# A change to a kernel

A Trainium2 kernel in Tile for eight cores. Each change is traced through the code before it is run; then its result is given, and at the end why.

## The inputs

From the reference program:

~~~python
D_MODEL = 1024
BATCH = 1
SEQ = 512
DEPTH = 1
PLE_DIM = 256
HEAD_DIM = 64
BRANCH_WIDTH = D_MODEL // 2
N_BRANCHES = 3
NSA_HEADS = BRANCH_WIDTH // HEAD_DIM
NSA_KV_GROUPS = 2
NSA_HPG = NSA_HEADS // NSA_KV_GROUPS
NSA_KV_WIDTH = NSA_KV_GROUPS * HEAD_DIM
NSA_GATE_WIDTH = 3 * NSA_HEADS
CMP_BLOCK = 32
CMP_STRIDE = 16
CMP_HIDDEN = 2 * HEAD_DIM
SEL_BLOCK = 64
SEL_TOPK = 16
WINDOW = 512
Q_BLOCK = 128
SG_GROUPS = 8
SG_CHUNK = 128
RWKV_HEADS = BRANCH_WIDTH // HEAD_DIM
DECAY_LORA = 64
AAA_LORA = 64
RK_SHIFT_WIDTH = 3 * BRANCH_WIDTH + DECAY_LORA + AAA_LORA
IN_SIZES = (BRANCH_WIDTH, 6 * NSA_KV_WIDTH, NSA_GATE_WIDTH, BRANCH_WIDTH,
            BRANCH_WIDTH, BRANCH_WIDTH, BRANCH_WIDTH,
            RK_SHIFT_WIDTH, BRANCH_WIDTH, N_BRANCHES * D_MODEL)
N_IN = 7 * BRANCH_WIDTH + 6 * NSA_KV_WIDTH + NSA_GATE_WIDTH + RK_SHIFT_WIDTH + N_BRANCHES * D_MODEL
NORM_EPS = 1e-6
LN_EPS = 1e-5
GN_EPS = 64e-5
MASK_NEG = -1e30
FORCE_BONUS = 1e4
~~~

The reference program's inputs, by name, type and shape, before any split over the cores:

~~~text
x: bfloat16 [1, 512, 1024]
p: bfloat16 [1, 1, 512, 256]
norm_g: bfloat16 [1, 1024]
w_in: bfloat16 [1, 1024, 9112]
cmp_w1: bfloat16 [1, 2, 32, 64, 128]
cmp_w2: bfloat16 [1, 2, 128, 64]
cmp_pe: bfloat16 [1, 2, 32, 64]
sg_ln_g: bfloat16 [1, 512]
sg_ln_b: bfloat16 [1, 512]
sg_w: bfloat16 [1, 8, 128, 128]
sg_b: bfloat16 [1, 8, 128]
rk_mu: bfloat16 [1, 1664]
rk_w0: bfloat16 [1, 512]
rk_w2: bfloat16 [1, 64, 512]
rk_a0: bfloat16 [1, 512]
rk_a2: bfloat16 [1, 64, 512]
rk_kk: bfloat16 [1, 8, 64]
rk_ka: bfloat16 [1, 8, 64]
rk_rk: bfloat16 [1, 8, 64]
rk_lnx_g: bfloat16 [1, 512]
rk_lnx_b: bfloat16 [1, 512]
w_branch: bfloat16 [1, 3, 512, 1024]
w_o: bfloat16 [1, 1024, 1024]
ple_norm_g: bfloat16 [1, 1024]
w_ple_gate: bfloat16 [1, 1024, 1024]
w_ple_proj: bfloat16 [1, 256, 1024]
final_norm_g: bfloat16 [1024]
~~~

## The kernel

This version passes the check below. Parts that the changes do not touch are left out, as marked.

~~~python
import concourse.bass as bass
from concourse import mybir
from concourse.replica_groups import get_cc_xor_peer_info
AF = mybir.ActivationFunctionType
ALU = mybir.AluOpType
AX = mybir.AxisListType
BF = mybir.dt.bfloat16
F32 = mybir.dt.float32
I8 = mybir.dt.int8
U8 = mybir.dt.uint8
GROUP = [list(range(8))]
E_OFF = 38.8
HALF_RATE = 0.5 * 0.6065306597126334
def input_shard_spec():
    ax = ("core_a", "core_b", "hbm")
    return {
        "sg_w": (None, ax, None, None),
        "sg_b": (None, ax, None),
        "rk_kk": (None, ax, None),
        "rk_ka": (None, ax, None),
        "rk_rk": (None, ax, None),
        "rk_w0": (None, ax),
# ... lines 23 to 31 left out
def kernel(tc, ins, outs):
    nc = tc.nc
    V, S, T, G = nc.vector, nc.scalar, nc.tensor, nc.gpsimd
    out = outs[0]
    W = ins["w_in"][0].rearrange("(a p) c -> p a c", p=128)
    with tc.sbuf_pool(name="sb", bufs=1) as sb, tc.sbuf_pool(name="rot", bufs=2) as rot, tc.psum_pool(name="ps", bufs=8) as pp:
# ... lines 38 to 41 left out
        def sbt(name, shape, dt=BF):
            if name in share:
                return sb.tile(shape, dt, name=name, tag=share[name])
            return sb.tile(shape, dt, name=name)
        cnt = [0]
        def ps(shape, dt=F32):
            cnt[0] += 1
            return pp.tile(shape, dt, name=f"ps{cnt[0]}", tag="ps")
# ... lines 50 to 66 left out
        NB = 9
        vinB = sbt("vinB", [NB, 128])
        mu = ins["rk_mu"][0]
        def dup(src):
            return src.unsqueeze(0).broadcast_to([2, 64]).unsqueeze(0)
        def row(r):
            return vinB[r:r + 1, :].rearrange("a (d c) -> a d c", d=2)
# ... lines 74 to 79 left out
        def wload(dst, off, idx=None):
            nc.sync.dma_start(dst, W[:, :, bass.ds(off + (pid if idx is None else idx) * 64, 64)])
        wA = sbt("wA", [128, 8, 128])
        nc.sync.dma_start(wA[:], W[:, :, 4888:5016])
# ... lines 84 to 90 left out
        nc.sync.dma_start(row(8), dup(ins["rk_rk"][0, 0]))
        nc.sync.dma_start(lw2[0:64], ins["rk_w2"][0].unsqueeze(1).broadcast_to([64, 2, 64]))
        nc.sync.dma_start(lw2[64:128], ins["rk_a2"][0].unsqueeze(1).broadcast_to([64, 2, 64]))
        wR = sbt("wR", [128, 8, 64])
        wload(wR[:], 3352)
# ... lines 96 to 134 left out
        nc.sync.dma_start(wPP[:], ins["w_ple_proj"][0].rearrange("(a p) c -> p a c", p=128))
        wB = [sbt(f"wB{n}", [128, 4, 1024]) for n in range(3)]
        wO = sbt("wO", [128, 8, 1024])
        def pieces(dst, src, n):
            v = src.rearrange("(r p) c -> p r c", p=128)
            return [nc.sync.dma_start(dst[:, r:r + 1, :], v[:, r:r + 1, :]) for r in range(n)]
        def wbload(n):
            return pieces(wB[n], ins["w_branch"][0, n], 4)
        wbload(1)
        late_loads = wbload(2) + pieces(wO, ins["w_o"][0], 8) + wbload(0)
# ... lines 145 to 147 left out
        def behind(dma, inst):
            info = mybir.DependencyInfo(mybir.DependencyClass.Sync, mybir.DependencyReason.DATA)
            tc.add_manual_dep(dma.ins, inst.ins.name, info, reason="bulk load behind the statistics exchange")
# ... lines 151 to 203 left out
        def warm_pe(n, width=512):
            pw = ps([128, 512])
            for _ in range(n):
                T.matmul(pw[:, 0:width], zeros[:, 0:128], zeros[:, 0:width], start=True, stop=True)
        warm_pe(8)
        junk = [[rot.tile([128, 512], BF, name=f"junk{i}{e}", tag=f"junk{e}") for e in range(2)] for i in range(4)]
        for i in range(4):
            S.activation(junk[i][0][:], x_sb[:, i, 0:512], AF.Square, accum_out=ssum[:, i:i + 1])
        def combine(g):
            q = slice(2 * g, 2 * g + 2)
            V.scalar_tensor_tensor(ssum[:, q], ssum[:, q], 1.0 / 1024, ssb[:, q], ALU.mult, ALU.add)
            G.tensor_tensor(rstd[:, q], ssum[:, q], nhalf[:, 0:2], ALU.pow)
        def diags(g):
            for i in (2 * g, 2 * g + 1):
                V.tensor_scalar(diag[:, i, :], ident[:], rstd[:, i:i + 1], None, ALU.mult)
# ... lines 219 to 224 left out
        for g in range(2):
            for kk in range(4):
# ... lines 227 to 233 left out
                if kk % 2 == 0:
                    V.tensor_tensor(dst, ph[:], normg[:, 2 * kk:2 * kk + 2].unsqueeze(2).broadcast_to([128, 2, 256]), ALU.mult)
                    if g == 0 and kk == 0:
                        diags(1)
                else:
                    for e in range(2):
                        S.activation(dst[:, e, :], ph[:, e, :], AF.Copy, scale=normg[:, 2 * kk + e:2 * kk + e + 1])
# ... lines 241 to 246 left out
        V.tensor_scalar(omu[:], vec[:, 0:4], -1.0, 1.0, ALU.mult, ALU.add)
        hb = sbt("hb", [128, 2], F32)
        V.tensor_scalar(hb[:], vec[:, 4:6], 0.5, None, ALU.mult)
        gs = sbt("gs", [128, 2], F32)
        V.tensor_scalar(gs[:, 0:1], vec[:, 7:8], 0.5, None, ALU.mult)
        V.tensor_scalar(gs[0:64, 1:2], vec[0:64, 7:8], 0.5, None, ALU.mult)
        V.tensor_scalar(gs[64:128, 1:2], vec[64:128, 7:8], -0.5, 1.0, ALU.mult, ALU.add)
        def proj(pj, w, parts, lo=0, hi=8):
            m = min(w.shape[2], 128)
            for a in range(lo, hi):
                for o in range(0, parts, m):
                    T.matmul(pj[o:o + m, :], w[:, a, :], hT[:, a, :], start=a == 0, stop=a == 7, skip_group_check=True)
        def mix_a(name, col, pj, parts):
            tmp = rot.tile([128, 520], BF, name=name + "_t", tag="mixt")
            V.memset(tmp[0:parts, 7:8], 0.0)
            S.activation(tmp[0:parts, 8:520], pj[0:parts, :], AF.Copy, scale=vec[0:parts, col:col + 1])
            return tmp
        def mix_b(name, col, pj, tmp, parts):
            res = sbt(name, [128, 512])
            V.scalar_tensor_tensor(res[0:parts, :], pj[0:parts, :], omu[0:parts, col:col + 1], tmp[0:parts, 7:519], ALU.mult, ALU.add)
            return res
        def mm(dst, lhs, rhs):
            T.matmul(dst, lhs, rhs, start=True, stop=True)
        def rowb(i):
            return rows[:, i, :].unsqueeze(1).broadcast_to([128, 4, 64])
        tht = sbt("tht", [128, 4, 195], F32)
        sil = sbt("sil", [128, 4, 192])
        tv = sbt("tv", [128, 4, 128])
        vx = sbt("vx", [128, 4, 2, 66])
        G.memset(vx[:, :, :, 64:66], 1.0)
        hsil = sbt("hsil", [128, 4, 64])
        mgr = sbt("mgr", [128, 8, 192])
        y0 = sbt("y0", [128, 4, 64])
        y1 = sbt("y1", [128, 4, 64])
        yr = [sbt(f"yr{n}", [128, 9, 64]) for n in range(3)]
        ysend = [sbt(f"ysend{n}", [128, 8, 64]) for n in range(3)]
        def send(n):
            with tc.collective(replica_groups=GROUP, shared_outs=[yr[n][:]], sems=1) as cc:
                (recv,) = cc.sems
                inc = cc.remote_dma_broadcast_einops(yr[n][0:64, 1:9, :], ysend[n][0:64], remote_sem=recv, rearrange="R p S f -> S p R f")
                inc += cc.remote_dma_broadcast_einops(yr[n][64:128, 0:8, :], ysend[n][64:128], remote_sem=recv, rearrange="R p S f -> S p R f")
                cc.wait_inc(recv, inc, acquire=[yr[n][:]])
        def turn(n, y):
            p = ps([128, 4, 128], BF)
            for i in range(4):
                for h in range(2):
                    T.transpose(p[h * 64:(h + 1) * 64, i, :], y[:, i, :], ident[:])
            S.copy(ysend[n][:].rearrange("p (a s) f -> p a (s f)", s=2), p[:])
        def bft(name):
            return sbt(name, [128, 8, 64])
        tl = {}
        mgv = mgr[:].rearrange("p r (m f) -> p (r m) f", m=3)
        def tail_x():
            pxo = ps([128, 8, 64], BF)
            for j in range(8):
                T.transpose(pxo[:, j, :], xo_in[:, j * 128:(j + 1) * 128], ident[0:64, 0:64])
            tl["xoT"] = bft("xoT")
            S.copy(tl["xoT"][:], pxo[:])
            ppt = ps([128, 4, 64], BF)
            for k in range(2):
                T.transpose(ppt[:, k, :], p_in[:, k * 128:(k + 1) * 128], ident[0:64, 0:64])
            T.transpose(ppt[:, 2, 0:8], vinC[:], ident[0:8, 0:8])
            tl["pT"] = sbt("pT", [128, 2, 64])
            V.tensor_copy(tl["pT"][:], ppt[:, 0:2, :])
            tl["vecC"] = sbt("vecC", [128, 8], F32)
            V.tensor_copy(tl["vecC"][:], ppt[:, 2, 0:8])
            ps2 = tl["pairsum"] = sbt("pairsum", [128, 2, 64], F32)
            for h in range(2):
                G.tensor_tensor(ps2[:, h, :], identf[:, 0:64], identf[:, 64:128], ALU.add)
        def tail_ple():
            ppp = ps([128, 512])
            for k in range(2):
                for h in range(2):
                    T.matmul(ppp[h * 64:(h + 1) * 64, :], tl["pT"][:, k, :], wPP[:, k, h * 512:(h + 1) * 512], start=k == 0, stop=k == 1, skip_group_check=True)
            tl["ple"] = sbt("ple", [128, 512])
            S.copy(tl["ple"][:], ppp[:])
        def pX_init():
            tl["pX"] = [ps([128, 4, 64]) for h in range(2)]
            for h in range(2):
                T.matmul(tl["pX"][h][:], twoI[:], tl["xoT"][:, 4 * h:4 * h + 4, :], start=True, stop=False, skip_group_check=True)
        def zmm(n, h):
            if h == 0 or n != 1:
                tl["z", n] = ps([128, 8, 64])
            for j in range(4 * h, 4 * h + 4):
                for r in range(4):
                    T.matmul(tl["z", n][:, j, :], wB[n][:, r, j * 128:(j + 1) * 128], yr[n][:, 2 * r + 1, :], start=r == 0, stop=r == 3)
        def zgate(n, h):
            if h == 0:
                tl["t", n] = bft(f"t{n}")
            q = slice(4 * h, 4 * h + 4)
            V.scalar_tensor_tensor(tl["t", n][:, q], mgv[:, 8 * n + 4 * h:8 * n + 4 * h + 4, :], 1.0, tl["z", n][:, q], ALU.add, ALU.mult)
        def omm(n, h, last=False):
            for j in range(8):
                for k in range(4 * h, 4 * h + 4):
                    T.matmul(tl["pX"][j // 4][:, j % 4, :], wO[:, k, j * 128:(j + 1) * 128], tl["t", n][:, k, :], start=False, stop=last and k == 7, skip_group_check=True)
        def background():
            stats = sbt("stats", [128, 4, 6], F32)
            gates = sbt("gates", [128, 4, 3], F32)
            mv_st = sbt("mv_st", [128, 4, 2], F32)
            st_all = sbt("st_all", [128, 8, 8], F32)
            def tok_evac(i, pt):
                V.bn_stats(stats[:, i, :], pt[:, 64:128])
                S.activation(tht[:, i, :], pt[:, 256:451], AF.Tanh, scale=0.5)
                V.bn_aggr(mv_st[:, i, :], stats[:, i, :])
                S.copy(tv[:, i, :], pt[:, 0:128])
                V.scalar_tensor_tensor(sil[:, i, :], tht[:, i, 0:192], 1.0, pt[:, 256:448], ALU.add, ALU.mult)
                return S.copy(vx[:, i, :, 0:64], pt[:, 128:256].rearrange("p (b f) -> p b f", b=2))
            prev = None
            for i in range(4):
                pt = ps([128, 452])
                for h in range(4):
                    for a in range(2 * h, 2 * h + 2):
                        T.matmul(pt[:, 0:451], hT[:, a, i * 128:(i + 1) * 128], wT[:, a, 0:451], start=a == 0, stop=a == 7)
                    if h == 1 and prev is not None:
                        tok_evac(i - 1, prev)
                    yield
                prev = pt
            ppe = ps([128, 32], BF)
            for v in range(2):
                T.transpose(ppe[v * 64:(v + 1) * 64, :], pe_in[:, v, :], ident[0:32, 0:32])
            pc = ps([128, 512])
            proj(pc, wC, 128, 0, 2)
            yield
            proj(pc, wC, 128, 2, 4)
            ev = tok_evac(3, prev)
            for d in late_loads:
                behind(d, ev)
            ms_loc = sbt("ms_loc", [128, 4], F32)
            G.tensor_tensor(ms_loc[:], mv_st[:, :, 0], mv_st[:, :, 0], ALU.mult)
            G.tensor_tensor(mv_st[:, :, 1], mv_st[:, :, 1], ms_loc[:], ALU.add)
            with tc.collective(replica_groups=GROUP, shared_outs=[st_all[:]], sems=1) as cc:
                (recv,) = cc.sems
                inc = cc.remote_dma_broadcast_einops(st_all[:], mv_st[:].rearrange("p a b -> p (a b)"), remote_sem=recv, repeat="R p f -> S p R f")
                cc.wait_inc(recv, inc, acquire=[st_all[:]])
            V.tensor_scalar(hsil[:], sil[:, :, 128:192], 0.5, None, ALU.mult)
            usg = sbt("usg", [128, 4, 64])
            V.scalar_tensor_tensor(usg[:], tv[:, :, 0:64], 0.5, sil[:, :, 64:128], ALU.mult, ALU.mult)
            V.tensor_scalar(gates[:], tht[:, :, 192:195], 0.25, 0.25, ALU.mult, ALU.add)
            peT = sbt("peT", [128, 2, 16])
            V.tensor_copy(peT[:].rearrange("p a b -> p (a b)"), ppe[:])
            yield
            proj(pc, wC, 128, 4, 6)
            yield
            proj(pc, wC, 128, 6, 8)
            yield
            sgm_w = sbt("sgm_w", [128, 128])
            G.affine_select(sgm_w[:], sgw[:], [[-1, 128]], ALU.is_ge, 0.0, base=0, channel_multiplier=1)
            pk = ps([128, 512])
            proj(pk, wS, 128, 0, 2)
            yield
            proj(pk, wS, 128, 2, 4)
            yield
            kcv = sbt("kcv", [128, 32, 16])
            S.copy(kcv[:].rearrange("p a b -> p (a b)"), pc[:])
            kpe = sbt("kpe", [128, 2, 32, 16])
            for o in range(2):
                V.tensor_tensor(kpe[:, o], kcv[:], peT[:, o, :].unsqueeze(1).broadcast_to([128, 32, 16]), ALU.add)
            proj(pk, wS, 128, 4, 6)
            yield
            proj(pk, wS, 128, 6, 8)
            pwt = ps([128, 130], BF)
            T.transpose(pwt[:, 0:128], sgm_w[:], ident[:])
            T.transpose(pwt[:, 128:129], sgb_in[:], ident[0:1, 0:1])
            yield
            phs = [ps([128, 32]) for v in range(2)]
            for l in range(16):
                for v in range(2):
                    lo, hi = v * 64, (v + 1) * 64
                    T.matmul(phs[v][:, 0:31], w1[lo:hi, l, :], kpe[lo:hi, 0, 0:31, l], start=l == 0, stop=False, skip_group_check=True)
            sgwT = sbt("sgwT", [128, 128])
            S.copy(sgwT[:], pwt[:, 0:128])
            sgb = sbt("sgb", [128, 1], F32)
            V.tensor_copy(sgb[:], pwt[:, 128:129])
# ... lines 420 to 431 left out
            def score(b, i):
                lo, hi = b * 64, (b + 1) * 64
                n = (i + 1) * 128
                sc = sc_t[b, i] = ps([128, 512])
                T.matmul(sc[:, 0:n], qT[lo:hi, i * 128:(i + 1) * 128], kT[lo:hi, 0:n], start=True, stop=False, skip_group_check=True)
                T.matmul(sc[:, n - 128:n], ident[:], mask_neg[:], start=False, stop=True, skip_group_check=True)
            def smax(b, i):
                V.reduce_max(mx[:, b, i:i + 1], sc_t[b, i][:, 0:(i + 1) * 128], axis=AX.X)
                V.tensor_scalar(nmx[:, b, i:i + 1], mx[:, b, i:i + 1], -0.125, None, ALU.mult)
            def expo(b, i):
                n = (i + 1) * 128
                pr = pr_t[b, i] = rot.tile([128, 512], BF, name=f"pr{b}{i}", tag="pr")
                S.activation(pr[:, 0:n], sc_t[b, i][:, 0:n], AF.Exp, bias=nmx[:, b, i:i + 1], scale=0.125)
            def trans(b, i):
                ptr = ps([128, 4, 128], BF)
                for k in range(i + 1):
                    T.transpose(ptr[:, k, :], pr_t[b, i][:, k * 128:(k + 1) * 128], ident[:])
                prT = prT_t[b, i] = rot.tile([128, 4, 128], BF, name=f"prT{b}{i}", tag="prT")
                if (b + i) % 2 == 0 or (b, i) == (1, 0):
                    S.copy(prT[:, 0:i + 1, :], ptr[:, 0:i + 1, :])
                else:
                    V.tensor_copy(prT[:, 0:i + 1, :], ptr[:, 0:i + 1, :])
            def av(b, i):
                if pos[b] is None or (b, i) == (1, 0):
                    pos[b] = ps([128, 4, 66])
                for k in range(i + 1):
                    T.matmul(pos[b][:, i, 0:65], prT_t[b, i][:, k, :], vx[:, k, b, 0:65], start=k == 0, stop=k == i)
            mg = sbt("mg", [128, 8, 3, 64])
            pms = {}
            def mg_mm(m, h):
                if h == 0:
                    pms[m] = ps([128, 512])
                for a in range(4 * h, 4 * h + 4):
                    T.matmul(pms[m][:], wM[:, a, m * 128:(m + 1) * 128], hT[:, a, :], start=a == 0, stop=a == 7)
            def mg_ev(m):
                S.activation(mg[:, :, m, :], pms[m][:].rearrange("p (s f) -> p s f", s=8), AF.Tanh, scale=0.5)
            gsil = sbt("gsil", [128, 4, 64])
            G.tensor_tensor(gsil[:], sil[:, :, 0:64], gates[:, :, 2:3].broadcast_to([128, 4, 64]), ALU.mult)
            vn = sbt("vn", [128, 4, 64])
            mean = sbt("mean", [128, 4], F32)
            srs = sbt("srs", [128, 4], F32)
            def sg_stats():
                sums = sbt("sums", [128, 4, 2], F32)
                V.tensor_reduce(sums[:].rearrange("p a b -> p (a b)"), st_all[:].rearrange("p r f -> p f r"), axis=AX.X, op=ALU.add)
                var = sbt("var", [128, 4], F32)
                V.tensor_scalar(mean[:], sums[:, :, 0], 0.125, None, ALU.mult)
                mm2 = sbt("mm2", [128, 4], F32)
                V.tensor_tensor(mm2[:], mean[:], mean[:], ALU.mult)
                V.scalar_tensor_tensor(var[:], sums[:, :, 1], 0.125, mm2[:], ALU.mult, ALU.subtract)
                V.tensor_scalar(var[:], var[:], 0.0, 1e-5, ALU.max, ALU.add)
                G.tensor_tensor(srs[:], var[:], nhalf[:, 0:4], ALU.pow)
            def sg_norm():
                for i in range(4):
                    V.tensor_scalar(vn[:, i, :], tv[:, i, 64:128], mean[:, i:i + 1], srs[:, i:i + 1], ALU.subtract, ALU.mult)
                V.tensor_tensor(vn[:], vn[:], rowb(0), ALU.mult)
                V.tensor_tensor(vn[:], vn[:], rowb(1), ALU.add)
            hids = []
            def cmp_a():
                for v in range(2):
                    hth = sbt(f"hth{v}", [128, 31], F32)
                    S.activation(hth[:], phs[v][:, 0:31], AF.Tanh, scale=0.5)
                    hh = sbt(f"hh{v}", [128, 31], F32)
                    V.scalar_tensor_tensor(hh[:], hth[:], 1.0, phs[v][:, 0:31], ALU.add, ALU.mult)
                    hid = sbt(f"hid{v}", [128, 31])
                    V.tensor_scalar(hid[:], hh[:], 0.5, None, ALU.mult)
                    hids.append(hid)
            kv = {}
            def cmp_b():
                pkc = ps([64, 128])
                mm(pkc[:, 0:31], w2c[:, 0, :], hids[0][:])
                mm(pkc[0:31, 64:128], hids[1][:], w2c[:, 1, :])
                kcmp = kv["k"] = sbt("kcmp", [64, 31])
                V.tensor_copy(kcmp[:], pkc[:, 0:31])
                vcmp = kv["v"] = sbt("vcmp", [31, 64])
                V.tensor_copy(vcmp[:], pkc[0:31, 64:128])
            rsum = sbt("rsum", [128, 3, 4], F32)
            def cmp_c():
                psc = ps([128, 4, 32])
                for i in range(4):
                    mm(psc[:, i, 0:31], qT[0:64, i * 128:(i + 1) * 128], kv["k"][:])
                scm = sbt("scm", [128, 4, 31], F32)
                V.tensor_tensor(scm[:], psc[:, :, 0:31], cmp_neg[:, :, 0:31], ALU.add)
                cmx = sbt("cmx", [128, 4], F32)
                V.reduce_max(cmx[:], scm[:], axis=AX.X)
                V.tensor_tensor(scm[:], scm[:], cmx[:].unsqueeze(2).broadcast_to([128, 4, 31]), ALU.subtract)
                pcx = kv["p"] = sbt("pcx", [128, 4, 31], F32)
                S.activation(pcx[:], scm[:], AF.Exp, scale=0.125)
            def cmp_d():
                V.reduce_sum(rsum[:, 0, :], kv["p"][:], axis=AX.X)
                pcb = kv["pb"] = sbt("pcb", [128, 4, 31])
                G.tensor_tensor(pcb[:], kv["p"][:], cmp_ok[:, :, 0:31], ALU.mult)
            def cmp_e():
                pct = ps([31, 4, 128], BF)
                for i in range(4):
                    T.transpose(pct[:, i, :], kv["pb"][:, i, :], ident[:])
                pcT = kv["pT"] = sbt("pcT", [31, 4, 128])
                S.copy(pcT[:], pct[:])
            def cmp_f():
                poc = kv["o"] = ps([128, 4, 64])
                for i in range(4):
                    mm(poc[:, i, :], kv["pT"][:, i, :], kv["v"][:])
            def sg_out():
                pmx = kv["mx"] = ps([128, 4, 64])
                mm(pmx[:], sgwT[:], vn[:])
            def sg_out2():
                V.scalar_tensor_tensor(y1[:], kv["mx"][:], sgb[:], usg[:], ALU.add, ALU.mult)
            oc = sbt("oc", [128, 4, 64])
            rinv = sbt("rinv", [128, 3, 4], F32)
            o0 = sbt("o0", [128, 2, 4, 64])
            def rb(b):
                return rinv[:, b, :].unsqueeze(2).broadcast_to([128, 4, 64])
            def cmp_g():
                V.reciprocal(rinv[:, 0, :], rsum[:, 0, :])
                V.reciprocal(rinv[:, 1, :], pos[0][:, :, 64])
                V.tensor_tensor(rinv[:, 0:2, :], rinv[:, 0:2, :], gates[:, :, 0:2].rearrange("p a b -> p b a"), ALU.mult)
                V.tensor_tensor(oc[:], kv["o"][:], rb(0), ALU.mult)
            def sel_out():
                V.tensor_tensor(o0[:, 0], pos[0][:, :, 0:64], rb(1), ALU.mult)
                V.tensor_tensor(oc[:], oc[:], o0[:, 0], ALU.add)
                V.tensor_tensor(o0[:, 0], oc[:], sil[:, :, 0:64], ALU.mult)
            def win_out(lo, hi):
                q = slice(lo, hi)
                V.reciprocal(rinv[:, 2, q], pos[1][:, q, 64])
                for i in range(lo, hi):
                    V.scalar_tensor_tensor(o0[:, 1, i], pos[1][:, i, 0:64], rinv[:, 2, i:i + 1], gsil[:, i, :], ALU.mult, ALU.mult)
                V.tensor_tensor(y0[:, q], o0[:, 0, q], o0[:, 1, q], ALU.add)
            def turn0(lo, hi):
                if lo > 0:
                    kv["t"] = ps([128, 4, 128], BF)
                p = kv["t"]
                for i in range(lo, hi):
                    for h in range(2):
                        T.transpose(p[h * 64:(h + 1) * 64, i, :], y0[:, i, :], ident[:])
                o = ysend[0][:].rearrange("p (a s) f -> p a (s f)", s=2)
                V.tensor_copy(o[:, lo:hi], p[:, lo:hi])
            order = [(b, 3 - i) for b in range(2) for i in range(4)]
            def send_mg():
                mg_ev(2)
                with tc.collective(replica_groups=GROUP, shared_outs=[mgr[:]], sems=1) as cc:
                    (recv,) = cc.sems
                    inc = cc.remote_dma_broadcast_einops(mgr[:], mg[:].rearrange("p s m f -> p s (m f)"), remote_sem=recv, rearrange="R p S f -> S p R f")
                    cc.wait_inc(recv, inc, acquire=[mgr[:]])
            def MG(m, h):
                return lambda: mg_mm(m, h)
            extra = {0: [MG(0, 0), cmp_a, sg_stats], 1: [MG(0, 1), cmp_b, sg_norm], 2: [MG(1, 0), lambda: mg_ev(0), sg_out, cmp_c],
                     3: [MG(1, 1), sg_out2, cmp_d], 4: [MG(2, 0), lambda: mg_ev(1), lambda: turn(1, y1), lambda: send(1), cmp_e], 5: [MG(2, 1), send_mg, cmp_f],
                     6: [tail_x], 7: [tail_ple, cmp_g, sel_out], 8: [lambda: zmm(1, 0), lambda: zmm(1, 1)],
                     9: [lambda: zmm(2, 0), lambda: win_out(1, 4), lambda: zgate(1, 0), lambda: zgate(2, 0)],
                     10: [lambda: turn0(1, 4), lambda: win_out(0, 1), lambda: zmm(2, 1), lambda: turn0(0, 1)]}
            for t in range(11):
                if t == 1:
                    smax(*order[0])
                if t < 8:
                    score(*order[t])
                    if t > 0:
                        smax(*order[t])
                if 0 <= t - 1 < 8:
                    expo(*order[t - 1])
                if 0 <= t - 2 < 8:
                    trans(*order[t - 2])
                for f in extra[t][:t < 10]:
                    f()
                if 0 <= t - 3 < 8:
                    av(*order[t - 3])
                for f in extra[t][t < 10:]:
                    f()
                yield
            send(0)
            pX_init()
            for h in range(2):
                q = slice(4 * h, 4 * h + 4)
                if h == 1:
                    zgate(1, 1)
                    zgate(2, 1)
                V.tensor_tensor(tl["t", 1][:, q], tl["t", 1][:, q], tl["t", 2][:, q], ALU.add)
                omm(1, h)
            yield
        bgen = background()
        def bg(n=1):
            for _ in range(n):
                next(bgen, None)
        pj = ps([128, 512])
        proj(pj, wA, 128)
        tmp = mix_a("mA", 0, pj, 128)
        mA = mix_b("mA", 0, pj, tmp, 128)
        pj = ps([128, 512])
        proj(pj, wK, 128)
        thl = sbt("thl", [64, 512])
        S.activation(thl[:], mA[0:64, :], AF.Tanh)
        tmp = mix_a("mK", 1, pj, 128)
        mK = mix_b("mK", 1, pj, tmp, 128)
        pW = ps([128, 512])
        mm(pW[:], lw2[0:64].rearrange("p d c -> p (d c)"), thl[:])
        pA = ps([128, 512])
        mm(pA[:], lw2[64:128].rearrange("p d c -> p (d c)"), mA[64:128, :])
        thw = sbt("thw", [128, 512], F32)
        S.activation(thw[:], pW[:], AF.Tanh, bias=hb[:, 0:1], scale=0.5)
        tha = sbt("tha", [128, 512])
        S.activation(tha[:], pA[:], AF.Tanh, bias=hb[:, 1:2], scale=0.5)
        pjV = ps([128, 512])
        proj(pjV, wV, 128)
        ksq = sbt("ksq", [64, 512])
        S.activation(ksq[:], mK[0:64, :], AF.Square, scale=vec[0:64, 6:7])
        pn = ps([128, 4])
        for c in range(4):
            mm(pn[:, c:c + 1], ksq[:, c * 128:(c + 1) * 128], ones[0:64, 0:1])
        cs = sbt("cs", [128, 4, 128], F32)
        e3 = sbt("e3", [128, 4, 128])
        eT = sbt("eT", [64, 4], F32)
        def scan(c):
            V.tensor_tensor_scan(cs[:, c, :], onesf[:], thw[:, c * 128:(c + 1) * 128], 0.0, ALU.add, ALU.add)
        def exps(g):
            q = slice(2 * g, 2 * g + 2)
            S.activation(e3[:, q], cs[:, q], AF.Exp, bias=cst[:, 1:2], scale=HALF_RATE)
            S.activation(e2[:, q, 2:130], cs[:, q], AF.Exp, bias=cst[:, 0:1], scale=-HALF_RATE)
        Kk = sbt("Kk", [128, 512])
        V.tensor_scalar(Kk[:], mK[:], vec[:, 6:7], None, ALU.mult)
        scan(0)
        scan(1)
        exps(0)
        n2 = sbt("n2", [128, 4], F32)
        V.tensor_scalar(n2[:], pn[:], 1e-24, None, ALU.max)
        V.reciprocal(n2[:], n2[:])
        pjR = ps([128, 512])
        proj(pjR, wR, 128, 0, 4)
        pnb = ps([64, 512])
        for c in range(4):
            mm(pnb[:, c * 128:(c + 1) * 128], n2[:, c:c + 1].broadcast_to([128, 64]), identf[:])
        proj(pjR, wR, 128, 4, 8)
        scan(2)
        scan(3)
        exps(1)
        Gm = sbt("Gm", [128, 512])
        V.tensor_scalar(Gm[:], tha[:], gs[:, 0:1], gs[:, 1:2], ALU.mult, ALU.add)
        KN = sbt("KN", [128, 512])
        G.tensor_copy(KN[64:128, :], mK[64:128, :])
        V.scalar_tensor_tensor(KN[0:64, :], mK[0:64, :], -1.0, pnb[:], ALU.mult, ALU.mult)
        Fm = sbt("Fm", [128, 512])
        V.tensor_tensor(Fm[:], Gm[:], KN[:], ALU.mult)
        BK = sbt("BK", [128, 4, 128])
        AR = sbt("AR", [128, 4, 2, 128])
        F4 = Fm[:].rearrange("p (c t) -> p c t", c=4)
        K4 = Kk[:].rearrange("p (c t) -> p c t", c=4)
        for g in range(2):
            q = slice(2 * g, 2 * g + 2)
            V.tensor_tensor(BK[:, q], F4[:, q], e3[:, q], ALU.mult)
            V.tensor_tensor(AR[:, q, 0, :], K4[:, q], e2[:, q, 1:129], ALU.mult)
        S.activation(eT[:], cs[0:64, :, 127], AF.Exp, scale=-HALF_RATE)
        tmpV = mix_a("mV", 3, pjV, 64)
        tmpR = mix_a("mR", 2, pjR, 128)
        def gt(name, w=128):
            return [sbt(f"{name}{g}", [128, 2, w]) for g in range(2)]
        RHS, Loff, LakT, A1T, A2T, A3T, TT = (gt(n) for n in ("RHS", "Loff", "LakT", "A1T", "A2T", "A3T", "TT"))
        L8, X0, X1, X2, WU, N4T = (gt(n) for n in ("L8", "X0", "X1", "X2", "WU", "N4T"))
        L2 = [sbt(f"L2{g}", [128, 2, 2, 128]) for g in range(2)]
        L4 = [sbt(f"L4{g}", [128, 2, 2, 128]) for g in range(2)]
        N1, N2 = {}, {}
        BKT = sbt("BKT", [128, 4, 128])
        VT = sbt("VT", [128, 4, 64])
        Lraw = gt("Lraw")
        Lakraw = gt("Lakraw")
        idb2 = ident[:].unsqueeze(1).broadcast_to([128, 2, 128])
        mu8 = masks[:].bitcast(U8)
        GR = range(2)
        def front(g):
# ... lines 697 to 700 left out
            for c in range(2):
                mm(pL[:, 1, c, :], AR[0:64, 2 * g + c, 0, :], BK[0:64, 2 * g + c, :])
            V.copy_predicated(LTd[:, q], mu8[:, 0, :].unsqueeze(1).broadcast_to([128, 2, 128]), pL[:, 0])
            V.copy_predicated(Ld[:, q], mu8[:, 1, :].unsqueeze(1).broadcast_to([128, 2, 128]), pL[:, 1])
            S.copy(Lraw[g][:], pL[:, 1])
            G.tensor_tensor(A1T[g][:], LTd[:, q], idb2, ALU.add)
            for c in range(2):
                G.affine_select(Loff[g][:, c, :], Lraw[g][:, c, :], [[-16, 8], [0, 16]], ALU.is_ge, 0.0, base=-16, channel_multiplier=1)
        def s1(g):
            p = ps([128, 2, 2, 128])
            for c in range(2):
                cc = 2 * g + c
                mm(p[:, 0, c, :], LTd[:, cc, :], Ld[:, cc, :])
                mm(p[:, 1, c, :], Ld[:, cc, :], LTd[:, cc, :])
            S.copy(L2[g][:], p[:])
        def s2(g):
            p = ps([128, 2, 2, 128])
            for c in range(2):
                mm(p[:, 0, c, :], L2[g][:, 1, c, :], L2[g][:, 0, c, :])
                mm(p[:, 1, c, :], L2[g][:, 0, c, :], L2[g][:, 1, c, :])
            S.copy(L4[g][:], p[:])
            p = ps([128, 2, 128])
            for c in range(2):
                mm(p[:, c, :], L2[g][:, 0, c, :], A1T[g][:, c, :])
            V.tensor_tensor(A2T[g][:], p[:], A1T[g][:], ALU.add)
        def s3(g):
            p = ps([128, 2, 2, 128])
            for c in range(2):
                mm(p[:, 0, c, :], L4[g][:, 1, c, :], L4[g][:, 0, c, :])
                mm(p[:, 1, c, :], L4[g][:, 0, c, :], A2T[g][:, c, :])
            S.copy(L8[g][:], p[:, 0])
            V.tensor_tensor(A3T[g][:], p[:, 1], A2T[g][:], ALU.add)
        def s4(g):
            p = ps([128, 2, 128])
            for c in range(2):
                mm(p[:, c, :], L8[g][:, c, :], A3T[g][:, c, :])
            V.tensor_tensor(TT[g][:], p[:], A3T[g][:], ALU.add)
        def s5(g):
            p = ps([128, 2, 2, 128])
            for c in range(2):
                mm(p[:, 0, c, :], TT[g][:, c, :], Loff[g][:, c, :])
                mm(p[:, 1, c, :], Loff[g][:, c, :], TT[g][:, c, :])
            N1[g] = sbt(f"N1{g}", [128, 2, 2, 128])
            S.copy(N1[g][:], p[:])
            p = ps([128, 2, 128])
            for c in range(2):
                mm(p[:, c, :], TT[g][:, c, :], RHS[g][:, c, :])
            V.tensor_copy(X0[g][:], p[:])
        def s6(g):
            p = ps([128, 2, 2, 128])
            for c in range(2):
                mm(p[:, 0, c, :], N1[g][:, 1, c, :], N1[g][:, 0, c, :])
                mm(p[:, 1, c, :], N1[g][:, 0, c, :], N1[g][:, 1, c, :])
            N2[g] = sbt(f"N2{g}", [128, 2, 2, 128])
            S.copy(N2[g][:], p[:])
            p = ps([128, 2, 128])
            for c in range(2):
                mm(p[:, c, :], N1[g][:, 1, c, :], X0[g][:, c, :])
            V.tensor_tensor(X1[g][:], p[:], X0[g][:], ALU.add)
        def s7(g):
            p = ps([128, 2, 2, 128])
            for c in range(2):
                mm(p[:, 0, c, :], N2[g][:, 0, c, :], N2[g][:, 1, c, :])
                mm(p[:, 1, c, :], N2[g][:, 1, c, :], X1[g][:, c, :])
            S.copy(N4T[g][:], p[:, 0])
            V.tensor_tensor(X2[g][:], p[:, 1], X1[g][:], ALU.add)
        def s8(g):
            p = ps([128, 2, 128])
            for c in range(2):
                mm(p[:, c, :], N4T[g][:, c, :], X2[g][:, c, :])
            V.tensor_tensor(WU[g][:], p[:], X2[g][:], ALU.add)
# ... lines 772 to 775 left out
        def bonus_0():
            G.tensor_scalar(rkk[64:128, :], Fm[64:128, :], vec[64:128, 8:9], None, ALU.mult)
            G.tensor_tensor(rkk[64:128, :], rkk[64:128, :], mR[64:128, :], ALU.mult)
        def bonus_a():
            pbo = ps([128, 4])
            for c in range(4):
                mm(pbo[:, c:c + 1], rkk[64:128, c * 128:(c + 1) * 128], ones[64:128, 0:1])
            V.tensor_copy(bon[:], pbo[:])
        def bonus_b():
            G.tensor_tensor(ymul[:], hsil[:], rowb(2), ALU.mult)
            G.tensor_tensor(yadd[:], VT[:], bon[:].unsqueeze(2).broadcast_to([128, 4, 64]), ALU.mult)
            G.tensor_tensor(yadd[:], yadd[:], rowb(3), ALU.add)
            G.tensor_tensor(yadd[:], yadd[:], hsil[:], ALU.mult)
        bg(3)
        for g in GR:
            front(g)
        bg(3)
        for g in GR:
            s1(g)
        mV = mix_b("mV", 3, pjV, tmpV, 64)
        qT = sbt("qT", [128, 512])
        S.copy(qT[64:128, :], pjV[64:128, :])
        S.copy(qT[0:64, :], pjV[64:128, :])
        pbt = ps([128, 4, 128], BF)
        for c in range(4):
            T.transpose(pbt[:, c, :], BK[:, c, :], ident[:])
        bg(3)
        for g in GR:
            s2(g)
        mR = mix_b("mR", 2, pjR, tmpR, 128)
        S.copy(BKT[:], pbt[:])
        pav = ps([128, 2, 4, 64], BF)
        for c in range(4):
            T.transpose(pav[:, 0, c, :], AR[0:64, c, 0, :], ident[0:64, 0:64])
            T.transpose(pav[:, 1, c, :], mV[0:64, c * 128:(c + 1) * 128], ident[0:64, 0:64])
        for g in GR:
            pak = ps([128, 2, 128])
            for c in range(2):
                mm(pak[:, c, :], BK[64:128, 2 * g + c, :], AR[64:128, 2 * g + c, 0, :])
            S.copy(Lakraw[g][:], pak[:])
            G.affine_select(LakT[g][:], Lakraw[g][:], [[0, 2], [1, 128]], ALU.is_gt, 0.0, base=0, channel_multiplier=-1)
        bonus_0()
        bg(3)
        for g in GR:
            s3(g)
        V.tensor_copy(VT[:], pav[:, 1])
        for g in GR:
            V.tensor_copy(RHS[g][:, :, 0:64], pav[:, 0, 2 * g:2 * g + 2, :])
        V.tensor_tensor(AR[:, :, 1, :], mR[:].rearrange("p (c t) -> p c t", c=4), e2[:, :, 2:130], ALU.mult)
        bg(3)
        for g in GR:
            s4(g)
        for g in GR:
            plv = ps([128, 2, 64])
            for c in range(2):
                mm(plv[:, c, :], LakT[g][:, c, :], VT[:, 2 * g + c, :])
            S.copy(RHS[g][:, :, 64:128], plv[:])
        bg(3)
        for g in GR:
            s5(g)
        MrbT, MrkT, Mraw = gt("MrbT"), gt("MrkT"), [sbt(f"Mraw{g}", [128, 2, 2, 128]) for g in range(2)]
        bg(3)
        for g in GR:
            s6(g)
        for g in GR:
            for h in range(2):
                prm = ps([128, 2, 128])
                for c in range(2):
                    mm(prm[:, c, :], BK[h * 64:(h + 1) * 64, 2 * g + c, :], AR[h * 64:(h + 1) * 64, 2 * g + c, 1, :])
                S.copy(Mraw[g][:, h], prm[:])
            G.affine_select(MrbT[g][:], Mraw[g][:, 0], [[0, 2], [1, 128]], ALU.is_ge, 0.0, base=0, channel_multiplier=-1)
            G.affine_select(MrkT[g][:], Mraw[g][:, 1], [[0, 2], [1, 128]], ALU.is_ge, 0.0, base=0, channel_multiplier=-1)
        for g in GR:
            s7(g)
        bonus_a()
        bonus_b()
        bg(3)
        for g in GR:
            s8(g)
        bg(3)
        pC = ps([64, 4, 64])
        T.matmul(pC[:], zeros[:, 0:64], zeros[:, 0:256], start=True, stop=False, skip_group_check=True)
        pY = ps([128, 4, 64])
        T.matmul(pY[:], zeros[:, 0:128], zeros[:, 0:256], start=True, stop=False, skip_group_check=True)
        for c in range(4):
            T.matmul(pY[:, c, :], MrkT[c // 2][:, c % 2, :], VT[:, c, :], start=False, stop=False, skip_group_check=True)
        for c in range(3):
            T.matmul(pC[:, c, :], BKT[:, c, 64:128], VT[:, c, :], start=False, stop=False, skip_group_check=True)
        GT = sbt("GT", [64, 4, 64], F32)
        RwT = [sbt(f"RwT{g}", [64, 2, 128]) for g in GR]
        idf64 = identf[0:64, 0:64].unsqueeze(1)
        for g in GR:
            n = 2 - g
            pGR = ps([64, 512])
            pG = pGR[:, 0:128].rearrange("p (a b) -> p a b", a=2)
            pRw = pGR[:, 256:512].rearrange("p (a b) -> p a b", a=2)
            for c in range(n):
                mm(pG[:, c, :], WU[g][:, c, 0:64], BKT[:, 2 * g + c, 0:64])
            for c in range(n):
                T.matmul(pC[:, 2 * g + c, :], BKT[:, 2 * g + c, 0:64], WU[g][:, c, 64:128], start=False, stop=g == 0 and c == 0, skip_group_check=True)
            V.tensor_tensor(GT[:, 2 * g:2 * g + n, :], pG[:, 0:n, :], idf64.broadcast_to([64, n, 64]), ALU.add)
            for c in range(2):
                mm(pRw[:, c, :], WU[g][:, c, 0:64], MrbT[g][:, c, :])
            V.tensor_tensor(RwT[g][:], pRw, AR[0:64, 2 * g:2 * g + 2, 1, :], ALU.add)
            for c in range(2):
                T.matmul(pY[:, 2 * g + c, :], MrbT[g][:, c, :], WU[g][:, c, 64:128], start=False, stop=g == 0 and c == 0, skip_group_check=True)
        Stf = sbt("Stf", [64, 4, 64], F32)
        Stb = sbt("Stb", [64, 4, 64])
        yst = sbt("yst", [128, 4, 6], F32)
        ymv = sbt("ymv", [128, 4, 2], F32)
        yve = sbt("yve", [128, 4], F32)
        yrs = sbt("yrs", [128, 4], F32)
        yn = sbt("yn", [128, 4, 64], F32)
        y2 = sbt("y2", [128, 4, 64])
        def state(c):
            if c > 0:
                T.matmul(pC[:, c, :], GT[:, c, :], Stf[:, c, :], start=False, stop=True, skip_group_check=True)
            S.activation(Stf[:, c + 1, :], pC[:, c, :], AF.Copy, scale=eT[:, c:c + 1])
            S.activation(Stb[:, c + 1, :], pC[:, c, :], AF.Copy, scale=eT[:, c:c + 1])
        def out_mm(c):
            T.matmul(pY[:, c, :], RwT[c // 2][:, c % 2, :], Stb[:, c, :], start=False, stop=True, skip_group_check=True)
        def norm_a():
            for c in range(4):
                V.bn_stats(yst[:, c, :], pY[:, c, :])
            for c in range(4):
                V.bn_aggr(ymv[:, c, :], yst[:, c, :])
            V.tensor_scalar(yve[:], ymv[:, :, 1], 64e-5, None, ALU.add)
            G.tensor_tensor(yrs[:], yve[:], nhalf[:, 0:4], ALU.pow)
            V.tensor_tensor(yn[:], pY[:], ymv[:, :, 0:1].broadcast_to([128, 4, 64]), ALU.subtract)
        def norm_b():
            V.tensor_tensor(yn[:], yn[:], yrs[:].unsqueeze(2).broadcast_to([128, 4, 64]), ALU.mult)
            G.tensor_tensor(yn[:], yn[:], ymul[:], ALU.mult)
            G.tensor_tensor(y2[:], yn[:], yadd[:], ALU.add)
        state(0)
        bg(1)
        state(1)
        out_mm(1)
        bg(1)
        state(2)
        out_mm(2)
        bg(1)
        out_mm(3)
        norm_a()
        bg(1)
        norm_b()
        bg(1)
        turn(2, y2)
        send(2)
        bg(60)
        HJ = [slice(4 * h, 4 * h + 4) for h in range(2)]
        def vb(lo):
            return tl["vecC"][:, lo:lo + 4].unsqueeze(2).broadcast_to([128, 4, 64])
        ple, pX = tl["ple"], tl["pX"]
        for h in range(2):
            zmm(0, h)
            zgate(0, h)
        omm(0, 0)
        omm(0, 1, last=True)
        x1g, sq1, x1b = bft("x1g"), bft("sq1"), bft("x1b")
        for h in range(2):
            V.tensor_tensor(x1g[:, HJ[h]], pX[h][:], vb(4 * h), ALU.mult)
            S.activation(sq1[:, HJ[h]], pX[h][:], AF.Square)
        pg = ps([128, 512])
        ps1 = ps([128, 2])
        def gmm(k):
            for h in range(2):
                T.matmul(pg[h * 64:(h + 1) * 64, :], x1g[:, k, :], wG[k // 4][:, k % 4, h * 512:(h + 1) * 512], start=k == 0, stop=k == 7, skip_group_check=True)
        for k in range(4):
            gmm(k)
        for j in range(8):
            for h in range(2):
                T.matmul(ps1[h * 64:(h + 1) * 64, 0:1], sq1[:, j, :], ones[:, 0:1], start=j == 0, stop=j == 7, skip_group_check=True)
        v1 = sbt("v1", [128, 1], F32)
        V.tensor_scalar(v1[:], ps1[:, 0:1], 4.0 / 1024, 16e-6, ALU.mult, ALU.add)
        r1 = sbt("r1", [128, 1], F32)
        G.tensor_tensor(r1[:], v1[:], nhalf[:, 0:1], ALU.pow)
        S.copy(x1b[:, HJ[0]], pX[0][:])
        V.tensor_copy(x1b[:, HJ[1]], pX[1][:])
        for k in range(4, 8):
            gmm(k)
        pxT = ps([128, 512], BF)
        for j in range(8):
            h = j // 4
            T.transpose(pxT[h * 64:(h + 1) * 64, (j % 4) * 128:(j % 4 + 1) * 128], x1b[:, j, :], ident[:])
        tg, ug, X2, Xp, X2g, fin = (sbt(n, [128, 512]) for n in ("tg", "ug", "X2t", "Xp", "X2g", "fin"))
        ssx = sbt("ssx", [128, 2], F32)
        HC = [slice(256 * h, 256 * h + 256) for h in range(2)]
        for h in range(2):
            S.activation(tg[:, HC[h]], pg[:, HC[h]], AF.Tanh, scale=r1[:])
            V.tensor_tensor(Xp[:, HC[h]], pxT[:, HC[h]], ple[:, HC[h]], ALU.add)
        for h in range(2):
            V.tensor_tensor(ug[:, HC[h]], tg[:, HC[h]], ple[:, HC[h]], ALU.mult)
        for h in range(2):
            V.tensor_tensor(X2[:, HC[h]], Xp[:, HC[h]], ug[:, HC[h]], ALU.add)
            sqo = sq1[:].rearrange("p a b -> p (a b)")[:, HC[h]]
            if h == 0:
                S.activation(sqo, X2[:, HC[h]], AF.Square, accum_out=ssx[:, h:h + 1])
            else:
                V.tensor_tensor_reduce(sqo, X2[:, HC[h]], X2[:, HC[h]], 1.0, 0.0, ALU.mult, ALU.add, ssx[:, h:h + 1])
        ps2 = ps([128, 2])
        for h in range(2):
            T.matmul(ps2[:, 0:1], tl["pairsum"][:].rearrange("p a b -> p (a b)"), ssx[:, h:h + 1], start=h == 0, stop=h == 1)
        v2 = sbt("v2", [128, 1], F32)
        V.tensor_tensor(X2g[:], X2[:], g3[:], ALU.mult)
        V.tensor_scalar(v2[:], ps2[:, 0:1], 1.0 / 1024, 4e-6, ALU.mult, ALU.add)
        r2 = sbt("r2", [128, 1], F32)
        G.tensor_tensor(r2[:], v2[:], nhalf[:, 0:1], ALU.pow)
        V.tensor_scalar(fin[:], X2g[:], r2[:], None, ALU.mult)
        ms.__exit__(None, None, None)
        allf = hT
        with tc.collective(replica_groups=GROUP, shared_outs=[allf[:]], sems=1) as cc:
            (recv,) = cc.sems
            for arm in tc.SwitchCoreId([mybir.EngineType.Pool], n=128):
                rank = arm.logical % 8
                to = get_cc_xor_peer_info(arm.logical, rank, node_id_4=arm.node_id_4)
                cc.remote_dma(allf[:, rank, :], fin[:], remote_sem=recv, pid=to.peer_pid, routing_id=to.peer_routing_id, dma_engine_mask=to.peer_dma_mask)
                if rank == 0:
                    total = sum(get_cc_xor_peer_info(arm.logical + r, r, node_id_4=arm.node_id_4).peer_dma_mask.bit_count() for r in range(8))
                    cc.wait_inc(recv, total, acquire=[allf[:]])
        ov = out[0].rearrange("(r t) (h c) -> h t r c", t=64, h=2)
        for h in range(2):
            nc.sync.dma_start(ov[h], allf[h * 64:(h + 1) * 64])
~~~

## The check

Each version is built for the chip and then run in the instruction-level simulator with its race detector on. The run must end, and the outputs must be finite and agree with the reference within bounds. A version can fail by a data race, a semaphore race, a deadlock, NaN or inf, wrong values, a read of memory that it has not written, or a refusal by the build. The simulator fills memory that was never written with NaN and refuses most reads of bytes that still belong to an earlier tile. Tile gives a tile its slot at its first write; tiles of one tag take their slots in the order in which the code first writes them, while other ready work may be reordered; a deadlock over slots is found when the kernel is built.

## Change 1, to the kernel above

~~~diff
--- before.py
+++ after.py
@@ -575,9 +575,9 @@
                 return lambda: mg_mm(m, h)
             extra = {0: [MG(0, 0), cmp_a, sg_stats], 1: [MG(0, 1), cmp_b, sg_norm], 2: [MG(1, 0), lambda: mg_ev(0), sg_out, cmp_c],
                      3: [MG(1, 1), sg_out2, cmp_d], 4: [MG(2, 0), lambda: mg_ev(1), lambda: turn(1, y1), lambda: send(1), cmp_e], 5: [MG(2, 1), send_mg, cmp_f],
-                     6: [tail_x], 7: [tail_ple, cmp_g, sel_out], 8: [lambda: zmm(1, 0), lambda: zmm(1, 1)],
-                     9: [lambda: zmm(2, 0), lambda: win_out(1, 4), lambda: zgate(1, 0), lambda: zgate(2, 0)],
-                     10: [lambda: turn0(1, 4), lambda: win_out(0, 1), lambda: zmm(2, 1), lambda: turn0(0, 1)]}
+                     6: [tail_x], 7: [tail_ple, cmp_g, sel_out], 8: [lambda: zmm(1, 0)],
+                     9: [lambda: zmm(1, 1), lambda: win_out(1, 4)],
+                     10: [lambda: zmm(2, 0), lambda: turn0(1, 4), lambda: win_out(0, 1), lambda: zgate(1, 0), lambda: zmm(2, 1), lambda: turn0(0, 1)]}
             for t in range(11):
                 if t == 1:
                     smax(*order[0])
@@ -589,11 +589,11 @@
                     expo(*order[t - 1])
                 if 0 <= t - 2 < 8:
                     trans(*order[t - 2])
-                for f in extra[t][:t < 10]:
+                for f in extra[t][:t < 9]:
                     f()
                 if 0 <= t - 3 < 8:
                     av(*order[t - 3])
-                for f in extra[t][t < 10:]:
+                for f in extra[t][t < 9:]:
                     f()
                 yield
             send(0)
@@ -602,7 +602,7 @@
                 q = slice(4 * h, 4 * h + 4)
                 if h == 1:
                     zgate(1, 1)
-                    zgate(2, 1)
+                zgate(2, h)
                 V.tensor_tensor(tl["t", 1][:, q], tl["t", 1][:, q], tl["t", 2][:, q], ALU.add)
                 omm(1, h)
             yield
@@ -873,9 +873,9 @@
                 mm(pG[:, c, :], WU[g][:, c, 0:64], BKT[:, 2 * g + c, 0:64])
             for c in range(n):
                 T.matmul(pC[:, 2 * g + c, :], BKT[:, 2 * g + c, 0:64], WU[g][:, c, 64:128], start=False, stop=g == 0 and c == 0, skip_group_check=True)
+            for c in range(2):
+                mm(pRw[:, c, :], WU[g][:, c, 0:64], MrbT[g][:, c, :])
             V.tensor_tensor(GT[:, 2 * g:2 * g + n, :], pG[:, 0:n, :], idf64.broadcast_to([64, n, 64]), ALU.add)
-            for c in range(2):
-                mm(pRw[:, c, :], WU[g][:, c, 0:64], MrbT[g][:, c, :])
             V.tensor_tensor(RwT[g][:], pRw, AR[0:64, 2 * g:2 * g + 2, 1, :], ALU.add)
             for c in range(2):
                 T.matmul(pY[:, 2 * g + c, :], MrbT[g][:, c, :], WU[g][:, c, 64:128], start=False, stop=g == 0 and c == 0, skip_group_check=True)
@@ -918,7 +918,7 @@
         norm_a()
         bg(1)
         norm_b()
-        bg(1)
+        bg(2)
         turn(2, y2)
         send(2)
         bg(60)
~~~

### Trace

1. The hunks in order.
 - Hunk 1 alters the `extra` table for t = 8, 9 and 10. It touches `tl["z", 1]`, `tl["z", 2]`, `tl["t", 1]`, tag "ps", `yr[1]` and `yr[2]`. `zgate(2, 0)` leaves the table.
 - Hunk 2 changes the split of `extra[t]` around `av` from `t < 10` to `t < 9`.
 - Hunk 3 calls `zgate(2, h)` for both h in the closing loop of `background`.
 - Hunk 4 moves the two `pRw` matmuls ahead of the `GT` add; both use the bank of `pGR`.
 - Hunk 5 turns `bg(1)` after `norm_b()` into `bg(2)`, ahead of `turn(2, y2)` and `send(2)`.

2. Hunks 1 and 2, the running order. The slice `[:t < 9]` is `[:1]` up to t = 8 and `[:0]` from t = 9.
 - t = 0: `MG(0, 0)` runs before any `av`, as before.
 - t = 8: `zmm(1, 0)`, then `av(*order[5])`.
 - t = 9: `av(*order[6])`, which is (1, 1), then `zmm(1, 1)` and `win_out(1, 4)`.
 - t = 10: `av(*order[7])`, which is (1, 0), then `zmm(2, 0)`, `turn0(1, 4)`, `win_out(0, 1)`, `zgate(1, 0)`, `zmm(2, 1)`, `turn0(0, 1)`.

 After the loop come `send(0)`, `pX_init()`, and `zgate(2, 0)` at h = 0.

3. Does `win_out(1, 4)` still see the right `pos[1]`? `av` makes a new tile for (1, 0), at t = 10. At t = 9 the name still holds the tile with i = 3, 2, 1 written, and `win_out` reads columns 1 to 3. `win_out(0, 1)` at t = 10 reads column 0 of the second tile, written by `av(1, 0)` just before. Both reads are covered.

4. z1. `zmm(1, 0)` meets `if h == 0 or n != 1:` with h = 0 and allocates. `zmm(1, 1)` has h = 1 and n = 1, so the condition is false and the same tile is kept. Columns 0 to 3 are written at t = 8 and 4 to 7 at t = 9. `zgate(1, 0)` at t = 10 reads 0 to 3, and `zgate(1, 1)` in the closing loop reads 4 to 7. All of it is written under that name first.

5. z2 under the same condition. `zmm(2, 0)` executes `tl["z", n] = ps([128, 8, 64])`; call that tile A. Its loop `for j in range(4 * h, 4 * h + 4)` covers j = 0, 1, 2, 3, each for r = 0 to 3, so only columns 0 to 3 of A are written. `zmm(2, 1)` has h = 1 and n = 2; `n != 1` is true, so a second tile, B, takes over the name. Its loop covers j = 4, 5, 6, 7 only: columns 4 to 7, bytes 1024 to 2047 of B's 2 KiB per partition.

 Who reads A after the change? In the older table `zgate(2, 0)` stood at t = 9, ahead of `zmm(2, 1)` at t = 10, so it picked up A. Now the only `zgate(2, 0)` is the `zgate(2, h)` at h = 0, which runs as Python after t = 10. By then `tl["z", 2]` is B.

6. That read by hand. With n = 2 and h = 0, `q = slice(4 * h, 4 * h + 4)` is 0:4. `tl["t", n] = bft(f"t{n}")` makes t2, so the output exists. The second tensor operand is `tl["z", n][:, q]`, which is B[:, 0:4], bytes 0 to 1023. Does any printed line write these bytes of B? The only writers through `tl["z", 2]` are the `zmm` matmuls, and `zmm(2, 0)` wrote A. `zmm(0, h)` later uses the key ("z", 0). Nothing writes B[:, 0:4].

 Might the `start=r == 0` matmul on columns 4 to 7 put something there? The Trainium skill's PSUM page says the first matmul of a group clears status bits over the whole bank but leaves the unwritten bytes with their old data. So the lower half of the bank holds whatever the slot's earlier tile left. Tag "ps" has 8 slots, and many more than 8 tiles have gone through them by t = 10, so these are most likely a released tile's bytes. This is a refused read either way, whether the bytes are stale or never written.

 Could A and B coincide in one bank and make the values right by chance? Even if A, which has no reader, frees its slot and B takes it, the bytes were written for A and belong to an earlier tile.

7. Does a slot deadlock come earlier, at the build? Tiles with a long life near t = 10 are z1 (until `zgate(1, 1)`), A (released after its matmuls, no reader), the two `pos[1]` tiles (until the `win_out` calls), `kv["t"]` (until `turn0(0, 1)`), B (until `zgate(2, 1)`), and then the two `pX` tiles. When `pX_init()` runs, z1 and B must remain; `kv["t"]` and the `pos` tiles drain through `V` work that needs no later "ps" tile. Two pX tiles plus z1 and B make four of eight. `turn(2, y2)` takes one tile and frees it with `S.copy`. No wait cycle shows in the printed lines.

8. Hunk 3, the rest. At h = 1 the order is `zgate(1, 1)`, `zgate(2, 1)`, then the add. `zgate(2, 1)` reads B[:, 4:8], which is written, into the same t2. Only the h = 0 half is faulty.

9. Hunk 4. `pRw` is columns 256 to 511 of `pGR`, `pG` columns 0 to 127. The `pRw` groups start with `start=True` in the bank where `pG` is complete but unread. The skill's PSUM page states that the start flag clears bits, not data, and no later matmul accumulates onto `pG`, so its values survive. The `GT` read by `V` and the matmul writes share a bank; Tile serializes same-bank pairs of two engines within a tensor, so no collision. `WU[g]` and `MrbT[g]` are written before this loop. This hunk is clean.

10. Hunk 5. Does the extra step make `zmm(2, 0)` read `yr[2]` before `send(2)`? The main stream has nine `bg(3)`, 27 steps, then four `bg(1)`, then `bg(2)`: 33. The printed yields ahead of the t loop are 16 + 8 = 24; lines 420 to 431 may hold more. With none hidden, step 25 is t = 0 and step 33 is t = 8; hidden yields only make it earlier. `zmm(2, 0)` is at t = 10, so it stays behind `send(2)`. `zmm(1, 0)` at t = 8 needs `send(1)` from t = 4, which holds.

11. Weighing. The one fault is step 6: after the move, `zgate(2, 0)` reads the half of the second z2 tile that no matmul writes. It is a matter of Python names, so it occurs on every schedule and every core. Wrong values would follow only if the read were let through; the check refuses it first. The slot count and hunks 4 and 5 show no earlier failure. The forecast is a failed check by a read of unwritten or another tile's memory.

Verdict before the run: it reads memory that it has not written, or goes out of bounds (chance of passing: 3 in 100).

### Result

The version read memory that it had not written, or went out of bounds.

~~~text
concourse.bass_interp.WorkerFailure: Worker process crashed during simulation: 1 (exit code 1), 2 (exit code 1), 3 (exit code 1), 4 (exit code 1), 5 (exit code 1), 6 (exit code 1), 7 (exit code 1), 8 (exit code 1)
Worker 1 raised RuntimeError: Attempt to read data for psum tensor ps104_1386 (id: 104) accessed memory that's potentially conflicting with
- ps71_1039 (line 49, id: 71)
- ps77_1089 (line 49, id: 77)
~~~

## Trying a fix

Step 6 found it. The refused read of ps104 is likely `zgate(2, 0)` on columns 0 to 3 of tile B; ps71 and ps77 are then earlier tiles whose bytes still lie in that slot. The repair must keep both z2 halves in one tile, as z1 does.

~~~diff
--- before.py
+++ after.py
@@ -326,5 +326,5 @@
                 T.matmul(tl["pX"][h][:], twoI[:], tl["xoT"][:, 4 * h:4 * h + 4, :], start=True, stop=False, skip_group_check=True)
         def zmm(n, h):
-            if h == 0 or n != 1:
+            if h == 0 or n == 0:
                 tl["z", n] = ps([128, 8, 64])
             for j in range(4 * h, 4 * h + 4):
~~~

Both `zmm(2, h)` calls now fill one bank, columns 0 to 3 and then 4 to 7, before either `zgate(2, h)` reads it. The second half's start flags clear only status bits, and the first half's groups are already complete. One "ps" tile fewer is taken; z1, z2 and the two pX tiles make four of eight. `zmm(0, h)` keeps its two tiles, each gated before the name moves. A deadlock or race hidden by the early stop is the remaining risk. Chance of passing: 90 in 100.

The patched version passed the check.

The pass confirms that one z2 tile cures the fault; it was not run on a chip. "The repair must keep both z2 halves in one tile" is false: a key for each half would also do. With one tile, `zgate(2, 0)` also depends on `zmm(2, 1)`, whose matmuls write the same bank. Which `ps` call made ps104 cannot be counted from the printed lines, since some allocations are left out; that is why the try says "likely". The hunks passed together; none is proven alone.

## Why change 1 failed

The check's rule decides the case: most reads of bytes that still belong to an earlier tile are refused, and this one was. Before the change, `zgate(2, 0)` stood at t = 9, ahead of the rebinding at t = 10, and that order protected it. A chip's result would also be wrong (not run): the Trainium skill's PSUM page says that unwritten bytes keep old data, so `t2`, and then the output, would use leftovers.

The trace in hindsight. The forecast was right, and step 6 decided it. Its guess that the slot held "a released tile's bytes" is borne out by the two earlier tiles that the message names.

The result also settles step 7's question for the failing version: the build found no slot deadlock, since the simulation started. All eight workers crashed, which fits step 11's claim about every core. Step 10 rested partly on left-out lines and said so: 27 + 4 + 2 = 33 steps and 16 + 8 = 24 printed yields recount correctly. The failing run does not prove steps 9 and 10, but the patched version keeps both edits and passed.

To carry over. When a call that reads a tile through a shared dictionary key is moved later, check whether another call rebinds that key in between, and whether the new tile's bytes at the read slice are written before the read, with the values that the read needs.
